# Two-layer transformer backbone with windowed and context attention, MLPs, spatial gating

A Trainium2 kernel in Tile, and a series of changes to it. Each change is traced through the code, then its result is given.

The kernel keeps 512 tokens resident and streams the weights packed in `wall` through `Weights`, which splits each 1536-column unit into F32R high and low parts held in three slots during attention and read by three matmuls per product. The attention phase runs over eight head pairs: `a_steps` projects token tiles, `evict` writes them to `ss`, `raw` and `vv`, and `f_steps` normalises and transposes them into `q1`, `q2` and `kk`. `s_steps` computes scores and softmax into `pbuf`, and `v_steps` transposes these and multiplies them by `vv`. `weave` interleaves a main list of steps with a fill list, so the code order decides which tile is written before which. Data dependencies and slot releases order the engines, `InOrder` pins chosen engines to code order, and the output projection, two MLPs and a gating block follow.

## The inputs

The reference program's inputs, by name, type and shape:

~~~text
x: float32 [1, 512, 1024]
c: float32 [1, 1024]
ctx: float32 [1, 256, 1024]
c_ctx: float32 [1024]
ada_w: float32 [2, 1024, 6144]
ada_b: float32 [2, 6144]
norm1_g: float32 [2, 1024]
norm2_g: float32 [2, 1024]
mlp_w1: float32 [2, 1024, 4096]
mlp_w2: float32 [2, 4096, 1024]
na_w_qkv: float32 [1, 1024, 3072]
na_q_norm: float32 [1, 64]
na_k_norm: float32 [1, 64]
na_rpb: float32 [1, 16, 15, 31]
na_w_o: float32 [1, 1024, 1024]
sg_w_in: float32 [1, 1024, 6144]
sg_b_in: float32 [1, 6144]
sg_ln_g: float32 [1, 3072]
sg_ln_b: float32 [1, 3072]
sg_w_s: float32 [1, 24, 128, 128]
sg_b_s: float32 [1, 24, 128]
sg_w_o: float32 [1, 3072, 1024]
~~~

## The kernel

This version passes the check below.

~~~python
from contextlib import ExitStack
import numpy as np
import concourse.bass as bass
import concourse.tile as tile
from concourse import mybir
from concourse.masks import make_identity
from concourse._compat import with_exitstack
F32 = mybir.dt.float32
F32R = mybir.dt.float32r
AF = mybir.ActivationFunctionType
ALU = mybir.AluOpType
AX = mybir.AxisListType
PSUM = bass.MemoryType.PSUM
P = 128
D = 1024
KC = D // P
T = 512
TC = 256
NPAIR = 8
HID = 4096
SGH = 3072
NG = 24
EPS = 1e-6
UNIT = 1536
KOFF = (0, 1, 3, 4)
COL_N1 = (0, 16)
COL_N2 = (8, 24)
COL_ADAB = 32
COL_BINU = 128
COL_CC = 152
NCOLS = 168
SECTIONS = [("qkv", NPAIR * KC, 384), ("o", KC * NPAIR, P),
            ("1a0", 128, P), ("2a0", 128, P), ("1a1", 128, P), ("2a1", 128, P),
            ("v", 6 * KC, 512),
            ("u0", 48, P), ("s0", 48, P), ("u1", 48, P), ("s1", 48, P),
            ("u2", 48, P), ("s2", 48, P), ("u3", 48, P), ("s3", 48, P),
            ("1b0", 128, P), ("2b0", 128, P), ("1b1", 128, P), ("2b1", 128, P)]
COLUMNS = sum(n * w for _, n, w in SECTIONS)
class Weights:
    def __init__(self, nc, raw_pool, pool, wall, ahead=2):
        self.nc, self.raw_pool, self.pool, self.ahead, self.wall = nc, raw_pool, pool, ahead, wall
        self.first, self.width = {}, {}
        c = 0
        for key, n, w in SECTIONS:
            self.first[key], self.width[key] = c, w
            c += n * w
        self.tiles = {}
        self.raw = {}
        self.loaded = self.done = 0
        self.more, self.parts = None, 4
    def load(self, unit, note=lambda i: None):
        while self.loaded <= min(unit, self.wall.shape[0] - 1):
            raw = self.raw_pool.tile([P, UNIT], F32, tag="raw", bufs=2, name="raw")
            note(self.nc.sync.dma_start(out=raw, in_=self.wall[self.loaded]))
            self.raw[self.loaded] = raw
            self.loaded += 1
    def casts(self, act, vec):
        self.load(self.done)
        raw = self.raw.pop(self.done)
        pool = self.more if self.more is not None and self.done % 4 == 3 else self.pool
        hi = pool.tile([P, UNIT], F32R, tag="whi", name="whi")
        lo = pool.tile([P, UNIT], F32R, tag="wlo", name="wlo")
        self.tiles[self.done] = (hi, lo)
        self.done += 1
        def part(c):
            cs = slice(c, c + UNIT // self.parts)
            act.copy(out=hi[:, cs], in_=raw[:, cs])
            vec.tensor_tensor(out=lo[:, cs], in0=raw[:, cs], in1=hi[:, cs], op=ALU.subtract)
        return [lambda c=c: part(c) for c in range(0, UNIT, UNIT // self.parts)]
    def upto(self, unit):
        while self.done <= min(unit, self.wall.shape[0] - 1):
            for part in self.casts(self.nc.scalar, self.nc.vector):
                part()
    def get(self, key, i):
        w = self.width[key]
        u, c = divmod(self.first[key] + i * w, UNIT)
        assert c + w <= UNIT
        self.upto(u + self.ahead - 1)
        hi, lo = self.tiles[u]
        return hi[:, c:c + w], lo[:, c:c + w]
@with_exitstack
def backbone_kernel(ctx: ExitStack, tc: tile.TileContext, x0T, xT, cols, ada0, ada1, qknorm, bias_t,
                    wall, wsT, bs, binv, lngb, out):
    nc = tc.nc
    vec, act, pe, pool = nc.vector, nc.scalar, nc.tensor, nc.gpsimd
    const = ctx.enter_context(tc.tile_pool(name="const", bufs=1))
    raw_pool = ctx.enter_context(tc.tile_pool(name="rawp", bufs=2))
    hp = ctx.enter_context(tc.tile_pool(name="hp", bufs=1))
    ps = ctx.enter_context(tc.tile_pool(name="ps", bufs=1, space=PSUM))
    def bank(tag, bufs):
        return ps.tile([P, 512], F32, tag=tag, bufs=bufs, name="ps_" + tag)
    def mm():
        return bank("mm", 3)
    W = Weights(nc, raw_pool, ctx.enter_context(tc.tile_pool(name="wa", bufs=3)), wall)
    ident = const.tile([P, P], F32, name="ident")
    make_identity(nc, ident)
    ones = const.tile([P, P], F32, name="ones")
    vec.memset(ones, 1.0)
    eps = const.tile([P, 1], F32, name="eps")
    vec.memset(eps, EPS)
    col = const.tile([P, NCOLS], F32, name="col")
    mod = const.tile([P, 96], F32, name="mod")
    modc = const.tile([P, 16], F32, name="modc")
    A1 = [const.tile([P, KC], F32, name=f"A1_{l}") for l in range(2)]
    A2 = [const.tile([P, KC], F32, name=f"A2_{l}") for l in range(2)]
    A1c = const.tile([P, KC], F32, name="A1c")
    def mcol(l, v, kc):
        i = (l * 6 + v) * KC + kc
        return mod[:, i:i + 1]
    def mvec(l, v):
        i = (l * 6 + v) * KC
        return mod[:, i:i + KC]
    h_hi = [hp.tile([P, T], F32R, tag=f"hh{k}", name=f"hh{k}") for k in range(KC)]
    h_lo = [hp.tile([P, T], F32R, tag=f"hl{k}", name=f"hl{k}") for k in range(KC)]
    class Norm:
        def __init__(self, sp):
            self.sp = sp
            self.acc = sp.tile([P, T], F32, tag="acc", name="acc")
        def add(self, k, xk, c0, c1, eng):
            a = self.acc[:, c0:c1]
            if k == 0:
                act.activation(out=a, in_=xk[:, c0:c1], func=AF.Square)
            else:
                sq = self.sp.tile([P, c1 - c0], F32, tag=f"sq{c1 - c0}", name="sq")
                act.activation(out=sq, in_=xk[:, c0:c1], func=AF.Square)
                eng.tensor_tensor(out=a, in0=a, in1=sq, op=ALU.add)
        def finish(self, c0, c1):
            w = c1 - c0
            sps = bank("s", 2)
            pe.matmul(sps[:, :w], lhsT=ones, rhs=self.acc[:, c0:c1], start=True, stop=True)
            r = self.sp.tile([P, T], F32, tag="rstd", name="rstd")[:, c0:c1]
            act.activation(out=r, in_=sps[:, :w], func=AF.Sqrt, scale=1.0 / D, bias=eps)
            vec.reciprocal(out=r, in_=r)
            return r
    def modulated(sp, x, r, c0, c1, A, shift, hi, lo):
        for k in range(KC):
            t = sp.tile([P, T // 2], F32, tag="nt", bufs=3, name="nt")
            xk, hk, lk = x[k][:, c0:c1], hi[k][:, c0:c1], lo[k][:, c0:c1]
            if k % 3 == 1:
                pool.tensor_tensor(out=t, in0=xk, in1=r, op=ALU.mult)
                act.activation(out=t, in_=t, func=AF.Identity, scale=A[:, k:k + 1], bias=shift(k))
                act.copy(out=hk, in_=t)
                vec.tensor_tensor(out=lk, in0=t, in1=hk, op=ALU.subtract)
            else:
                vec.scalar_tensor_tensor(out=t, in0=xk, scalar=A[:, k:k + 1], in1=r, op0=ALU.mult, op1=ALU.mult)
                act.activation(out=hk, in_=t, func=AF.Identity, bias=shift(k))
                vec.scalar_tensor_tensor(out=lk, in0=t, scalar=shift(k), in1=hk, op0=ALU.add, op1=ALU.subtract)
    in_order = tc.keep_in_program_order
    class InOrder:
        def __init__(self, engine):
            self.engine = engine
        def __getattr__(self, name):
            f = getattr(self.engine, name)
            return lambda *a, **k: in_order(f(*a, **k))
    HALVES = ((0, T // 2), (T // 2, T))
    def products(o, terms, start, stop, shared=False, eng=pe):
        n = len(terms) * 3
        i = 0
        for (ah, al), (bh, bl) in terms:
            for a, b in ((ah, bh), (ah, bl), (al, bh)):
                eng.matmul(o, lhsT=a, rhs=b, start=start and i == 0, stop=stop and i == n - 1,
                           skip_group_check=shared)
                i += 1
    def qkv_products(o, t, w, k, begin=True, shared=False, eng=pe):
        if t < 4:
            s = slice(t * P, (t + 1) * P)
            products(o[:, :384], [((h_hi[k][:, s], h_lo[k][:, s]), w)], begin and k == 0, k == KC - 1,
                     eng=eng)
        else:
            s = slice((t - 4) * P, (t - 3) * P)
            products(o[:, :256], [((hc_hi[k][:, s], hc_lo[k][:, s]), (w[0][:, P:], w[1][:, P:]))],
                     begin and k == 0, k == KC - 1, shared, eng)
    act.dma_start(out=col, in_=cols)
    cb_pool = ExitStack()
    cbp = cb_pool.enter_context(tc.tile_pool(name="cbp", bufs=1, side="right"))
    cb = cbp.tile([P, D], F32, name="cb")
    gain = const.tile([P, 2, 64], F32, name="gain")
    kgain = const.tile([P, 64], F32, name="kgain")
    hc_stack = ExitStack()
    hcp = hc_stack.enter_context(tc.tile_pool(name="hcp", bufs=1))
    hc_hi = [hcp.tile([P, TC], F32R, name=f"hch{k}") for k in range(KC)]
    hc_lo = [hcp.tile([P, TC], F32R, name=f"hcl{k}") for k in range(KC)]
    def gains(o, scale, n0):
        vec.scalar_tensor_tensor(out=o, in0=scale, scalar=1.0, in1=col[:, n0:n0 + KC],
                                 op0=ALU.add, op1=ALU.mult)
    pre_stack = ExitStack()
    pre = pre_stack.enter_context(tc.tile_pool(name="pre", bufs=1))
    cc = pre.tile([P, KC, 32], F32, name="cc")
    vec.memset(cc, 0.0)
    act.activation(out=cc[:, :, :2], in_=col[:, COL_CC:COL_CC + 16].rearrange("p (k i) -> p k i", i=2), func=AF.Silu)
    o0 = [mm(), mm(), mm(), bank("o", 1)]
    oc = bank("t", 2)
    o0 += [oc[:, :256], oc[:, 256:]]
    with pre_stack:
        x0l = pre.tile([P, KC, T], F32, name="x0l")
        x0c = pre.tile([P, KC, TC], F32, name="x0c")
        rl = pre.tile([P, T], F32, name="rl")
        rc = pre.tile([P, TC], F32, name="rc")
        junk = pre.tile([P, 1], F32, name="junk")
        x0 = [x0l[:, :, :TC], x0l[:, :, TC:], x0c]
        pe_, vec_, act_ = InOrder(pe), InOrder(vec), InOrder(act)
        def squares(i):
            sq = pre.tile([P, KC, TC], F32, tag="psq", bufs=2, name="psq")
            for ks in (slice(0, KC // 2), slice(KC // 2, KC)):
                act_.activation(out=sq[:, ks], in_=x0[i][:, ks], func=AF.Square)
            return sq
        def fold(sq):
            h = KC // 2
            vec_.tensor_tensor(out=sq[:, :h], in0=sq[:, :h], in1=sq[:, h:], op=ALU.add)
        def total(sq, n):
            sps = bank("s", 2)
            for k in range(n):
                pe_.matmul(sps[:, :TC], lhsT=ones, rhs=sq[:, k], start=k == 0, stop=k == n - 1)
            return sps[:, :TC]
        def root(total, rr):
            act_.activation(out=rr, in_=total, func=AF.Sqrt, scale=1.0 / D, bias=eps)
            vec_.reciprocal(out=rr, in_=rr)
        def ada_load(g):
            aw = []
            for k in range(0, KC, 4):
                a = pre.tile([P, 4, 2, 256], F32, tag="aw", bufs=6, name="aw")
                for j in range(4):
                    src = ada0[k + j].rearrange("p (s c) -> p s c", s=2)[:, :, g * 256:(g + 1) * 256]
                    in_order(nc.sync.dma_start(out=a[:, j], in_=src))
                aw.append(a)
            return aw
        def ada_rows(g, aw):
            r = bank("s", 2)
            for k in range(KC):
                for n in range(4):
                    ns = slice(32 * n, 32 * n + 32)
                    pe_.matmul(r[ns, :P], lhsT=cc[:, k], rhs=aw[k // 4][:, k % 4, n // 2, (n % 2) * P:(n % 2 + 1) * P],
                              start=k == 0, stop=k == KC - 1, tile_position=(0, 32 * n))
            row = pre.tile([P, P], F32, tag="row", bufs=2, name="row")
            act_.copy(out=row, in_=r[:, :P])
            return row
        def ada_cols(g, row):
            tp = bank("t", 2)
            pe_.transpose(tp[:, :P], row, ident)
            tpv = tp[:, :P].rearrange("p (s c i) -> p s c i", s=2, c=2)
            def two(ap):
                return ap.rearrange("p (s c) -> p s c", s=2)[:, :, 2 * g:2 * g + 2]
            gs = slice(2 * g, 2 * g + 2)
            for m, A, i in ((mod[:, 0:16], A1[0], 0), (modc, A1c, 1)):
                vec_.tensor_tensor(out=two(m), in0=tpv[:, :, :, i], in1=two(col[:, COL_ADAB:COL_ADAB + 16]), op=ALU.add)
                vec_.scalar_tensor_tensor(out=A[:, gs], in0=m[:, KC + 2 * g:KC + 2 * g + 2], scalar=1.0,
                                         in1=col[:, COL_N1[0] + 2 * g:COL_N1[0] + 2 * g + 2],
                                         op0=ALU.add, op1=ALU.mult)
        lat = (x0l, rl, h_hi, h_lo, A1[0], mod)
        con = (x0c, rc, hc_hi, hc_lo, A1c, modc)
        def chunks(g, tokens, first=(), then=()):
            xs, rr, hi, lo, A, B = tokens
            ks = (2 * g, 2 * g + 1)
            ts = [pre.tile([P, T], F32, tag="h32", bufs=3, name="h32")[:, :rr.shape[-1]] for k in ks]
            for step in first:
                step()
            for k, t in zip(ks, ts):
                vec_.scalar_tensor_tensor(out=t, in0=xs[:, k], scalar=A[:, k:k + 1], in1=rr, op0=ALU.mult, op1=ALU.mult)
                act_.activation(out=hi[k], in_=t, func=AF.Identity, bias=B[:, k:k + 1])
            for k, t in zip(ks, ts):
                vec_.scalar_tensor_tensor(out=lo[k], in0=t, scalar=B[:, k:k + 1], in1=hi[k], op0=ALU.add, op1=ALU.subtract)
            for step in then:
                step()
        def lat_products(k, ts=range(4)):
            for t in ts:
                qkv_products(o0[t], t, W.get("qkv", k), k, eng=pe_)
        def con_products(g):
            for k in (2 * g, 2 * g + 1):
                for t in (4, 5):
                    qkv_products(o0[t], t, W.get("qkv", k), k, begin=t != 5, shared=True, eng=pe_)
        W.ahead = 1
        act_.activation(out=junk, in_=eps, func=AF.Sqrt)
        in_order(nc.sync.dma_start(out=x0[0], in_=x0T[0]))
        in_order(nc.sync.dma_start(out=x0[1], in_=x0T[1]))
        aw = [ada_load(0)]
        W.load(0, in_order)
        aw.append(ada_load(1))
        in_order(nc.sync.dma_start(out=x0[2], in_=x0T[2]))
        W.load(1, in_order)
        aw.append(ada_load(2))
        aw.append(ada_load(3))
        for n in range(2):
            o = bank("s", 2)
            for i in range(4):
                pe_.matmul(o[:, i * P:(i + 1) * P], lhsT=cc[:, 4 * n + i, 0:1].broadcast_to([P, P]), rhs=ident,
                           start=True, stop=True)
            act_.copy(out=cb[:, n * 512:(n + 1) * 512], in_=o)
        sa = squares(0)
        ta = total(sa, KC)
        sb = squares(1)
        fold(sb)
        tb = total(sb, KC // 2)
        root(ta, rl[:, :TC])
        root(tb, rl[:, TC:])
        row = ada_rows(0, aw[0])
        cast = W.casts(act_, vec_)
        cast[0]()
        ada_cols(0, row)
        chunks(0, lat, (), cast[1:])
        sc = squares(2)
        fold(sc)
        lat_products(0)
        row = ada_rows(1, aw[1])
        lat_products(1, range(2))
        ada_cols(1, row)
        lat_products(1, range(2, 4))
        chunks(1, lat)
        tc_ = total(sc, KC // 2)
        root(tc_, rc)
        cast = W.casts(act_, vec_)
        for step in cast:
            step()
        lat_products(2)
        chunks(0, con)
        row = ada_rows(2, aw[2])
        lat_products(3, range(2))
        ada_cols(2, row)
        lat_products(3, range(2, 4))
        chunks(1, con)
        con_products(0)
        chunks(2, lat)
        con_products(1)
        lat_products(4)
        row = ada_rows(3, aw[3])
        chunks(2, con)
        lat_products(5, range(2))
        ada_cols(3, row)
        lat_products(5, range(2, 4))
        con_products(2)
        chunks(3, lat)
        lat_products(6)
        for step in W.casts(act_, vec_):
            step()
        lat_products(7)
        chunks(3, con)
        con_products(3)
        for step in W.casts(act_, vec_):
            step()
        W.ahead = 2
        act.dma_start(out=gain[:, 0], in_=qknorm[0].partition_broadcast(P))
        act.dma_start(out=gain[:, 1], in_=qknorm[0].partition_broadcast(P))
        act.dma_start(out=kgain, in_=qknorm[1].partition_broadcast(P))
        vec.tensor_scalar(out=kgain, in0=kgain, scalar1=0.125, scalar2=None, op0=ALU.mult)
        vec.tensor_tensor(out=gain, in0=gain, in1=kgain.unsqueeze(1).broadcast_to([P, 2, 64]), op=ALU.mult)
    ap_stack = ExitStack()
    otp = ap_stack.enter_context(tc.tile_pool(name="otp", bufs=1, side="right", reuse_waits="tile"))
    OT = [otp.tile([P, T], F32, tag=f"ot{p}", name=f"ot{p}") for p in range(NPAIR - 1)]
    at_stack = ExitStack()
    aq = at_stack.enter_context(tc.tile_pool(name="aq", bufs=1, reuse_waits="tile"))
    at = at_stack.enter_context(tc.tile_pool(name="at", bufs=1, reuse_waits="tile"))
    def ada_block(i):
        idx = 16 + i
        a = cbp.tile([P, D], F32, tag="adaraw", name="adaraw")
        nc.sync.dma_start(out=a, in_=ada1[i])
        vec.tensor_tensor_reduce(out=a, in0=a, in1=cb, scale=1.0, scalar=0.0, op0=ALU.mult, op1=ALU.add,
                                 accum_out=mod[:, idx:idx + 1])
        if idx % KC == KC - 1:
            s = idx - KC + 1
            vec.tensor_tensor(out=mod[:, s:s + KC], in0=mod[:, s:s + KC],
                              in1=col[:, COL_ADAB + s:COL_ADAB + s + KC], op=ALU.add)
            l, v = divmod(idx // KC, 6)
            if v == 1:
                gains(A1[l], mvec(l, 1), COL_N1[l])
            if v == 4:
                gains(A2[l], mvec(l, 4), COL_N2[l])
    NPB = 8
    NV = [3, 3, 3, 3, 3, 3]
    vv = [[at.tile([P, 256], F32R, name=f"vv{b}_{t}") for b in range(NV[t])] for t in range(6)]
    pbuf = [at.tile([P, 640], F32, name=f"pb{i}") for i in range(NPB)]
    for b in pbuf:
        pool.memset(b.rearrange("p (s k) -> p s k", s=2)[:, :, :64], 0.0)
    bt = at.tile([P, 5, 256], F32, name="bt")
    pool.memset(bt[:, 4], 0.0)
    pairs = {}
    pe_ = InOrder(pe)
    RAW_BUFS = (2, 1, 2)
    def evict(p, t, o):
        st = pairs.setdefault(p, {"raw": {}})
        if "ss" not in st:
            st["ss"] = aq.tile([P, 20], F32, tag="ss", bufs=2, name="ss")
        n, s0 = (256, t * 4) if t < 4 else (128, 16 + (t - 4) * 2)
        i = t // 2
        if i not in st["raw"]:
            st["raw"][i] = aq.tile([P, 2, n], F32, tag=f"raw{i}", bufs=RAW_BUFS[i], name=f"raw{i}")
        sq = aq.tile([P, 256], F32, tag="sqa", bufs=2, name="sqa")
        act.activation(out=sq[:, :n], in_=o[:, :n], func=AF.Square)
        act.copy(out=st["raw"][i][:, t % 2], in_=o[:, :n])
        ov = o[:, n:n + 128].rearrange("p (h d) -> p h d", h=2)
        vx = vv[t][p % NV[t]].rearrange("p (x d) -> p x d", d=64)
        vhv, vlv = vx[:, 0:4:3], vx[:, 1:3]
        act.copy(out=vhv, in_=ov)
        vec.tensor_tensor(out=vlv, in0=ov, in1=vhv, op=ALU.subtract)
        last = vec.reduce_sum(st["ss"][:, s0:s0 + n // 64], sq[:, :n].rearrange("p (h d) -> p h d", d=64),
                              axis=AX.X)
        if p > 0 and t < 4 and 4 * (p - 1) + t < 24:
            with tc.issue_after(last.ins):
                ada_block(4 * (p - 1) + t)
    def a_steps(p, ts):
        open_ = {}
        def step(t, k):
            if k == 0:
                open_[t] = mm()
            qkv_products(open_[t], t, W.get("qkv", p * KC + k), k, eng=pe_)
            if k == KC - 1:
                evict(p, t, open_[t])
        return [lambda t=t, k=k: step(t, k) for t in ts for k in range(KC)]
    def f_steps(p):
        def norm():
            st = pairs[p]
            ss, raw = st["ss"], st["raw"]
            act.activation(out=ss, in_=ss, func=AF.Sqrt, scale=1.0 / 64, bias=eps)
            vec.reciprocal(out=ss, in_=ss)
            for i, n in ((2, 4), (0, 8), (1, 8)):
                rv = raw[i].rearrange("p t (h d) -> p (t h) d", d=64)
                vec.tensor_tensor(out=rv, in0=rv, in1=ss[:, 8 * i:8 * i + n].unsqueeze(2).broadcast_to([P, n, 64]),
                                  op=ALU.mult)
            for r in (raw[0], raw[1]):
                pool.tensor_tensor(out=r[:, :, :P], in0=r[:, :, :P],
                                   in1=gain.rearrange("p h d -> p (h d)").unsqueeze(1).broadcast_to([P, 2, P]),
                                   op=ALU.mult)
        def split(srcs):
            tb = bank("t", 2)
            n = len(srcs) * P
            for i, s in enumerate(srcs):
                pe_.transpose(tb[:, i * P:(i + 1) * P], s, ident)
            hi = aq.tile([P, T], F32R, tag="th", bufs=2, name="th")[:, :n]
            lo = aq.tile([P, T], F32R, tag="tl", bufs=2, name="tl")[:, :n]
            act.copy(out=hi, in_=tb[:, :n])
            vec.tensor_tensor(out=lo, in0=tb[:, :n], in1=hi, op=ALU.subtract)
            return hi, lo
        def keys(context):
            if context:
                pairs[p]["qk"] = [[aq.tile([P, n], F32R, tag=f"{w}_{h}", name=f"{w}_{h}") for h in range(2)]
                                  for w, n in (("q1", T), ("q2", T), ("kk", 960))]
            raw, kk = pairs[p]["raw"], pairs[p]["qk"][2]
            cs = slice(T, T + TC) if context else slice(0, T)
            hi, lo = split([raw[2][:, t, :] for t in range(2)] if context else
                           [raw[t // 2][:, t % 2, P:] for t in range(4)])
            for h in range(2):
                s = slice(64 * h, 64 * h + 64)
                nc.sync.dma_start(out=kk[h][:64, cs].bitcast(F32), in_=hi[s].bitcast(F32))
                nc.sync.dma_start(out=kk[h][64:, cs].bitcast(F32), in_=lo[s].bitcast(F32))
        def queries():
            raw, (q1, q2, _) = pairs[p]["raw"], pairs[p]["qk"]
            hi, lo = split([raw[t // 2][:, t % 2, :P] for t in range(4)])
            for h in range(2):
                s = slice(64 * h, 64 * h + 64)
                nc.sync.dma_start(out=q1[h][:64].bitcast(F32), in_=hi[s].bitcast(F32))
                nc.sync.dma_start(out=q1[h][64:].bitcast(F32), in_=lo[s].bitcast(F32))
                nc.sync.dma_start(out=q2[h][:64].bitcast(F32), in_=lo[s].bitcast(F32))
                nc.sync.dma_start(out=q2[h][64:].bitcast(F32), in_=hi[s].bitcast(F32))
        return [norm, lambda: keys(True), lambda: keys(False), queries]
    def both(kk, j):
        a = 64 * KOFF[j]
        if a == 0:
            return kk[:, :T + TC].rearrange("p (s k) -> p s k", k=256)[:, 0:3:2]
        return kk[:, a:a + 2 * (T - a)].rearrange("p (s k) -> p s k", s=2)[:, :, :256]
    def s_steps(n):
        p, h = divmod(n, 2)
        sm = []
        def step(j):
            q1, q2, kk = (a[h] for a in pairs[p]["qk"])
            if j == 0:
                nc.sync.dma_start(out=bt[:, :4], in_=bias_t[n])
                sm.append(at.tile([P, 3, 4], F32, tag="sm", bufs=2, name="sm"))
            m = sm[0]
            pb = pbuf[(4 * n + j) % NPB].rearrange("p (s k) -> p s k", s=2)[:, :, 64:]
            s = bank("s", 2)
            js = slice(j * P, (j + 1) * P)
            keys = both(kk, j)
            pe_.matmul(s, lhsT=q1[:, js], rhs=keys, start=True, stop=False)
            pe_.matmul(s, lhsT=q2[:, js], rhs=keys, start=False, stop=True)
            jc = slice(j, j + 1)
            vec.tensor_tensor_reduce(out=pb, in0=s.rearrange("p (s k) -> p s k", s=2), in1=bt[:, j:5:4 - j], scale=-1.0,
                                     scalar=3e38, op0=ALU.add, op1=ALU.min, accum_out=m[:, 0, jc])
            act.activation(out=pb, in_=pb, func=AF.Exp, scale=-1.0, bias=m[:, 0, jc], accum_out=m[:, 1, jc])
            if j == 3:
                vec.reciprocal(out=m[:, 2], in_=m[:, 1])
                for i in range(4):
                    pb = pbuf[(4 * n + i) % NPB]
                    pool.tensor_scalar(out=pb[:, 64:], in0=pb[:, 64:], scalar1=m[:, 2, i:i + 1], scalar2=0.0,
                                       op0=ALU.mult, op1=ALU.add)
        return [lambda j=j: step(j) for j in range(4)]
    KEY_TILES = ((4, [(j, 384) for j in range(4)]), (5, [(j, 512) for j in range(4)]),
                 (0, [(0, 64), (1, 0)]), (1, [(0, 192), (1, 128), (2, 0)]),
                 (2, [(1, 256), (2, 128), (3, 64)]), (3, [(2, 256), (3, 192)]))
    oh, ol = h_hi, h_lo
    def rowmajor(ap):
        return ap.rearrange("p (r g c) -> p g r c", r=8, g=8)
    def v_steps(n):
        p, h = divmod(n, 2)
        vs = slice(128 * h, 128 * h + 128)
        split, o = {}, []
        def turn(i):
            kt, blocks = KEY_TILES[i]
            tb = bank("t", 2)
            cs = slice(blocks[0][0] * P, (blocks[-1][0] + 1) * P)
            for j, c0 in blocks:
                pe_.transpose(tb[:, j * P:(j + 1) * P], pbuf[(4 * n + j) % NPB][:, c0:c0 + P], ident)
            ph = at.tile([P, T], F32R, tag="ph", bufs=2, name="ph")
            pl = at.tile([P, T], F32R, tag="pl", bufs=2, name="pl")
            act.copy(out=ph[:, cs], in_=tb[:, cs])
            vec.tensor_tensor(out=pl[:, cs], in0=tb[:, cs], in1=ph[:, cs], op=ALU.subtract)
            split[i] = ph[:, cs], pl[:, cs], cs
        def multiply(i):
            if i == 0:
                o.append(bank("o", 1))
            kt = KEY_TILES[i][0]
            ph, pl, cs = split[i]
            for a, part in enumerate((ph, pl)):
                pe_.matmul(o[0][:, cs], lhsT=vv[kt][p % NV[kt]][:, vs], rhs=part, start=i == 0 and a == 0,
                           stop=i == 5 and a == 1)
        def grid(ap):
            return ap.rearrange("p (g r c) -> p g r c", g=8, r=8)
        def finish():
            main, other = slice(64 * h, 64 * h + 64), slice(64 - 64 * h, 128 - 64 * h)
            side = at.tile([P, T], F32, tag="side", bufs=1, name="side")[main]
            act.copy(out=side, in_=o[0][other])
            if p < NPAIR - 1:
                vec.tensor_tensor(out=rowmajor(OT[p][main]), in0=grid(o[0][main]), in1=grid(side), op=ALU.add)
            else:
                vec.tensor_tensor(out=side, in0=o[0][main], in1=side, op=ALU.add)
                act.copy(out=rowmajor(oh[p][main]), in_=grid(side))
                vec.tensor_tensor(out=rowmajor(ol[p][main]), in0=grid(side), in1=rowmajor(oh[p][main]), op=ALU.subtract)
        def step(i):
            if i > 1:
                multiply(i - 2)
            if i < 6:
                turn(i)
            if i == 7:
                finish()
        return [lambda i=i: step(i) for i in range(8)]
    def weave(main, fill):
        for i, e in enumerate(main):
            e()
            for f in fill[i * len(fill) // len(main):(i + 1) * len(fill) // len(main)]:
                f()
    def order(names, **steps):
        return [steps[n[0]][int(n[1:])] for n in names.split() if int(n[1:]) < len(steps[n[0]])]
    def o_halves(k):
        act.copy(out=oh[k], in_=OT[k])
        vec.tensor_tensor(out=ol[k], in0=OT[k], in1=oh[k], op=ALU.subtract)
    o_open = {}
    def o_steps(ms, ks):
        def step(m, k):
            if k == 0:
                o_open[m] = mm() if m < 3 else bank("s", 2)
            products(o_open[m], [(W.get("o", m * NPAIR + k), (oh[k], ol[k]))], k == 0, k == NPAIR - 1, eng=pe_)
        return [lambda m=m, k=k: step(m, k) for k in ks for m in ms]
    for t in range(6):
        evict(0, t, o0[t])
    f = f_steps(0)
    f[0]()
    a = a_steps(1, (0, 1, 4))
    weave([lambda: None, f[1], f[2], f[3]], a[:12] + a[12:])
    for p in range(NPAIR):
        s = s_steps(2 * p)
        v = v_steps(2 * p - 1) if p else []
        if p + 1 < NPAIR:
            fill = a_steps(p + 1, (5, 2, 3))
        else:
            fill = o_steps(range(3), range(2, 5))
        weave(order("s0 v0 v1 s1 v2 s2 v3 v4 s3 v5 v6 v7", s=s, v=v), fill)
        s = s_steps(2 * p + 1)
        v = v_steps(2 * p)
        if p + 1 < NPAIR:
            f = f_steps(p + 1)
            if p + 2 < NPAIR:
                fill = a_steps(p + 2, (0, 1, 4))
            else:
                for k in range(6):
                    o_halves(k)
                fill = o_steps(range(3), range(2))
            weave(order("f0 s0 v0 v1 s1 f1 v2 s2 v3 f2 v4 s3 v5 f3 v6 v7", s=s, v=v, f=f), fill)
        else:
            o_halves(6)
            weave(order("s0 s1 v0 v1 s2 s3 v2 v3 v4 v5 v6 v7", s=s, v=v), o_steps(range(3), range(5, 7)))
    W.ahead = 1
    weave(v_steps(2 * NPAIR - 1), o_steps((3,), range(7)))
    for f in o_steps(range(4), (7,)):
        f()
    W.ahead = 2
    at_stack.close()
    hc_stack.close()
    W.more = ctx.enter_context(tc.tile_pool(name="wb", bufs=1, reuse_waits="tile"))
    banks = [3]
    def mm():
        i = banks[0] % 6
        banks[0] += 1
        return bank(*(("mm", 3), ("mm", 3), ("mm", 3), ("t", 2), ("t", 2), ("o", 1))[i])
    xp = ctx.enter_context(tc.tile_pool(name="xp", bufs=1, reuse_waits="tile"))
    xall = xp.tile([P, KC, T], F32, name="xall")
    for i in range(2):
        ks = slice(i * KC // 2, (i + 1) * KC // 2)
        nc.sync.dma_start(out=xall[:, ks], in_=xT[:, ks])
    x = [xall[:, k] for k in range(KC)]
    def normed(nm, A, shift):
        def go(c0, c1):
            r = nm.finish(c0, c1)
            modulated(xp, x, r, c0, c1, A, shift, h_hi, h_lo)
        return go
    def residual(sec, K, hi, lo, gate, opened=(), tail=0, nm=None, then=None, dst=None):
        def wts(m):
            return [W.get(sec, m * K + k) for k in range(K)]
        def update(m, o, c0, c1, eng):
            vec.scalar_tensor_tensor(out=x[m][:, c0:c1], in0=o[:, c0:c1], scalar=gate(m), in1=x[m][:, c0:c1],
                                     op0=ALU.mult, op1=ALU.add)
            if nm is not None:
                nm.add(m, x[m], c0, c1, eng)
            if dst is not None:
                act.dma_start(out=dst[m][:, c0:c1], in_=x[m][:, c0:c1])
        for m in opened:
            update(m, opened[m], 0, T, pool)
        for m in range(len(opened), KC - tail):
            o = mm()
            w = wts(m)
            products(o, [(w[k], (hi[k], lo[k])) for k in range(K)], True, True)
            update(m, o, 0, T, pool)
        if tail:
            ms = range(KC - tail, KC)
            w = {m: wts(m) for m in ms}
            o = {m: mm() for m in ms}
            for c0, c1 in HALVES:
                for m in ms:
                    products(o[m][:, c0:c1], [(w[m][k], (hi[k][:, c0:c1], lo[k][:, c0:c1])) for k in range(K)],
                             True, True)
                    update(m, o[m], c0, c1, vec)
                if then is not None:
                    then(c0, c1)
    nm = Norm(xp)
    residual("o", NPAIR, oh, ol, lambda m: mcol(0, 2, m), o_open, tail=3, nm=nm,
             then=normed(nm, A2[0], lambda k: mcol(0, 3, k)))
    ap_stack.close()
    def mlp(l, s, ada_from, ada_to, nm, then, dst):
        with tc.tile_pool(name=f"mlp{l}", bufs=1, reuse_waits="tile") as sp:
            nxt = ada_from
            for half in range(2):
                hh, hl = [], []
                sec = f"1{s}{half}"
                def hidden(m, o):
                    r = sp.tile([P, T], F32, tag="relu", bufs=2, name="relu")
                    act.activation(out=r, in_=o, func=AF.Relu)
                    vec.scalar_tensor_tensor(out=r, in0=o, scalar=0.0, in1=r, op0=ALU.max, op1=ALU.mult)
                    a = sp.tile([P, T], F32R, tag=f"mh{m}", name=f"mh{m}")
                    b = sp.tile([P, T], F32R, tag=f"ml{m}", name=f"ml{m}")
                    act.copy(out=a, in_=r)
                    last = vec.tensor_tensor(out=b, in0=r, in1=a, op=ALU.subtract)
                    hh.append(a), hl.append(b)
                    return last
                lead = 4 if half == 0 else 0
                w = [[W.get(sec, m * KC + k) for k in range(KC)] for m in range(lead)]
                o = [mm() for m in range(lead)]
                if lead:
                    for c0, c1 in HALVES:
                        for k in range(KC):
                            for m in range(lead):
                                products(o[m][:, c0:c1], [(w[m][k], (h_hi[k][:, c0:c1], h_lo[k][:, c0:c1]))],
                                         k == 0, k == KC - 1)
                for m in range(16):
                    if m < lead:
                        om = o[m]
                    else:
                        wm = [W.get(sec, m * KC + k) for k in range(KC)]
                        om = mm()
                        products(om, [(wm[k], (h_hi[k], h_lo[k])) for k in range(KC)], True, True)
                    last = hidden(m, om)
                    for _ in range(2):
                        if nxt < ada_to:
                            with tc.issue_after(last.ins):
                                ada_block(nxt)
                            nxt += 1
                fin = half == 1
                residual(f"2{s}{half}", 16, hh, hl, lambda m: mcol(l, 5, m), tail=2 if fin else 0,
                         nm=nm if fin else None, then=then if fin else None, dst=dst if fin else None)
    nm = Norm(xp)
    mlp(0, "a", 24, 80, nm, normed(nm, A1[1], lambda k: mcol(1, 0, k)), None)
    cb_pool.close()
    with tc.tile_pool(name="sg", bufs=1, reuse_waits="tile") as sp:
        v = sp.tile([P, 4, SGH], F32, name="v")
        stats = [sp.tile([P, 6, 6], F32, name=f"st{n}") for n in range(4)]
        mv = sp.tile([P, 4, 2], F32, name="mv")
        rs = sp.tile([P, 4], F32, name="rs")
        for b in range(6):
            w = [W.get("v", b * KC + k) for k in range(KC)]
            bb = sp.tile([P, 512], F32, tag="bc", bufs=2, name="bc")
            act.dma_start(out=bb, in_=binv[b].partition_broadcast(P))
            for n in range(4):
                ns = slice(n * P, (n + 1) * P)
                o = mm()
                products(o, [((h_hi[k][:, ns], h_lo[k][:, ns]), w[k]) for k in range(KC)], True, True)
                vs = v[:, n, b * 512:(b + 1) * 512]
                vec.tensor_tensor(out=vs, in0=o, in1=bb, op=ALU.add)
                act.activation(out=vs, in_=vs, func=AF.Gelu)
                vec.bn_stats(out=stats[n][:, b], in_=vs)
        for n in range(4):
            vec.bn_aggr(out=mv[:, n], in_=stats[n])
        act.activation(out=rs, in_=mv[:, :, 1], func=AF.Sqrt, bias=eps)
        vec.reciprocal(out=rs, in_=rs)
        nmr = sp.tile([P, 4], F32, name="nmr")
        vec.scalar_tensor_tensor(out=nmr, in0=mv[:, :, 0], scalar=-1.0, in1=rs, op0=ALU.mult, op1=ALU.mult)
        def layer_norm(b):
            gl = sp.tile([P, 512], F32, tag="bc", bufs=2, name="bc")
            act.dma_start(out=gl, in_=lngb[b].partition_broadcast(P))
            gb, lb = gl[:, :256], gl[:, 256:]
            vs = v[:, :, b * 256:(b + 1) * 256]
            for n in range(4):
                act.activation(out=vs[:, n], in_=vs[:, n], func=AF.Identity, scale=rs[:, n:n + 1],
                               bias=nmr[:, n:n + 1])
            vec.tensor_tensor(out=vs, in0=vs, in1=gb.unsqueeze(1).broadcast_to([P, 4, 256]), op=ALU.mult)
            (vec if b == 0 else pool).tensor_tensor(out=vs, in0=vs, in1=lb.unsqueeze(1).broadcast_to([P, 4, 256]), op=ALU.add)
        layer_norm(0)
        nm = Norm(xp)
        for part in range(4):
            gh, gl = [], []
            for i in range(6):
                g = part * 6 + i
                if g % 2 == 0 and g < NG - 2:
                    layer_norm(g // 2 + 1)
                bsb = sp.tile([P, P], F32, tag="bsb", bufs=2, name="bsb")
                act.dma_start(out=bsb, in_=bs[g].partition_broadcast(P))
                ws = sp.tile([P, P], F32, tag="ws", bufs=2, name="ws")
                act.dma_start(out=ws, in_=wsT[g])
                o = mm()
                w = [W.get(f"u{part}", i * KC + k) for k in range(KC)]
                products(o, [(w[k], (h_hi[k], h_lo[k])) for k in range(KC)], True, True)
                u = sp.tile([P, T], F32, tag="u", bufs=3, name="u")
                act.activation(out=u, in_=o, func=AF.Gelu, bias=col[:, COL_BINU + g:COL_BINU + g + 1])
                s = bank("s", 2)
                for n in range(4):
                    pe.matmul(s[:, n * P:(n + 1) * P], lhsT=v[:, n, g * P:(g + 1) * P], rhs=ws,
                              start=True, stop=True)
                gt = sp.tile([P, T], F32, tag="gt", bufs=1, name="gt")
                vec.tensor_tensor(out=gt.rearrange("p (n t) -> p n t", n=4),
                                  in0=s.rearrange("p (n t) -> p n t", n=4),
                                  in1=bsb.unsqueeze(1).broadcast_to([P, 4, P]), op=ALU.add)
                vec.tensor_tensor(out=u, in0=u, in1=gt, op=ALU.mult)
                a = sp.tile([P, T], F32R, tag=f"gh{i}", name=f"gh{i}")
                b = sp.tile([P, T], F32R, tag=f"gl{i}", name=f"gl{i}")
                act.copy(out=a, in_=u)
                vec.tensor_tensor(out=b, in0=u, in1=a, op=ALU.subtract)
                gh.append(a), gl.append(b)
            fin = part == 3
            residual(f"s{part}", 6, gh, gl, lambda m: mcol(1, 2, m), tail=5 if fin else 0,
                     nm=nm if fin else None,
                     then=normed(nm, A2[1], lambda k: mcol(1, 3, k)) if fin else None)
    mlp(1, "b", 80, 80, None, None, out)
def _token_order():
    t = np.arange(T).reshape(8, 8, 8)
    return t.transpose(1, 0, 2).reshape(-1)
def _stationary(w):
    k, m = w.shape
    return w.reshape(k // P, P, m // P, P).transpose(2, 0, 1, 3).reshape(-1, P, P)
def _wall(f):
    p = {"qkv": f["na_w_qkv"][0].reshape(KC, P, 3, NPAIR, P).transpose(3, 0, 1, 2, 4).reshape(-1, P, 384),
         "o": _stationary(f["na_w_o"][0])}
    for l, s in ((0, "a"), (1, "b")):
        for h in range(2):
            cut = slice(h * HID // 2, (h + 1) * HID // 2)
            p[f"1{s}{h}"] = _stationary(f["mlp_w1"][l][:, cut])
            p[f"2{s}{h}"] = _stationary(f["mlp_w2"][l][cut])
    win = f["sg_w_in"][0]
    p["v"] = win[:, SGH:].reshape(KC, P, 6, 512).transpose(2, 0, 1, 3).reshape(-1, P, 512)
    for t in range(4):
        cut = slice(t * SGH // 4, (t + 1) * SGH // 4)
        p[f"u{t}"] = _stationary(win[:, cut])
        p[f"s{t}"] = _stationary(f["sg_w_o"][0][cut])
    flat = np.concatenate([p[k].transpose(1, 0, 2).reshape(P, -1) for k, _, _ in SECTIONS], 1)
    pad = -COLUMNS % UNIT
    flat = np.concatenate([flat, np.zeros((P, pad), flat.dtype)], 1)
    return flat.reshape(P, -1, UNIT).transpose(1, 0, 2)
def _bias(rpb):
    j = np.arange(4)[:, None, None]
    qt = np.arange(P)[None, :, None]
    kt = np.arange(256)[None, None, :]
    qcol = 16 * j + 8 * (qt // 64) + qt % 8
    qrow = (qt // 8) % 8
    kcol = 8 * (np.array(KOFF)[:, None, None] + kt // 64) + kt % 8
    krow = (kt // 8) % 8
    w0 = np.clip(qcol - 8, 0, 48)
    valid = (kcol >= w0) & (kcol < w0 + 16)
    rr = np.broadcast_to(krow - qrow + 7, valid.shape)
    cr = np.clip(kcol - qcol + 15, 0, 30)
    b = rpb[:, rr, cr]
    b = np.where(valid[None], b, np.float32(-1e30)).astype(rpb.dtype, copy=False)
    return b.transpose(0, 2, 1, 3)
def _arrange(i):
    f = {k: np.asarray(v) for k, v in i.items()}
    order = _token_order()
    a = {}
    xk = f["x"][0].T.reshape(KC, P, T)
    a["xT"] = xk.transpose(1, 0, 2)
    x0 = xk[:, :, order]
    a["ctxT"] = f["ctx"][0].T.reshape(KC, P, TC)
    a["x0T"] = np.stack([v.transpose(1, 0, 2) for v in (x0[:, :, :TC], x0[:, :, TC:], a.pop("ctxT"))], 0)
    def colv(v):
        return v.reshape(-1, P).T
    a["cols"] = np.concatenate(
        [colv(f["norm1_g"][0]), colv(f["norm2_g"][0]), colv(f["norm1_g"][1]), colv(f["norm2_g"][1]),
         colv(f["ada_b"].reshape(-1)), colv(f["sg_b_in"][0, :SGH]),
         np.stack([colv(f["c"][0]), colv(f["c_ctx"])], -1).reshape(P, 16)], 1)
    a["ada0"] = f["ada_w"][0, :, :2 * D].reshape(KC, P, 2 * D)
    rest = np.concatenate([f["ada_w"][0, :, 2 * D:], f["ada_w"][1]], 1)
    a["ada1"] = rest.T.reshape(-1, P, D)
    a["qknorm"] = np.concatenate([f["na_q_norm"], f["na_k_norm"]], 0)
    a["bias_t"] = _bias(f["na_rpb"][0])
    a["wall"] = _wall(f)
    a["wsT"] = f["sg_w_s"][0].transpose(0, 2, 1)
    a["bs"] = f["sg_b_s"][0]
    a["binv"] = f["sg_b_in"][0, SGH:].reshape(6, 512)
    a["lngb"] = np.concatenate([f["sg_ln_g"][0].reshape(12, 256), f["sg_ln_b"][0].reshape(12, 256)], 1)
    return {k: np.ascontiguousarray(v) for k, v in a.items()}
_ORDER = ["x0T", "xT", "cols", "ada0", "ada1", "qknorm", "bias_t", "wall", "wsT", "bs", "binv", "lngb"]
def kernel(**inputs):
    import concourse.bacc as _bacc
    from concourse.bass_utils import run_bass_kernel_spmd as _run
    arrays = _arrange(inputs)
    nc = _bacc.Bacc("TRN2", target_bir_lowering=False, num_devices=1)
    args = [nc.dram_tensor(k, arrays[k].shape, mybir.dt.from_np(arrays[k].dtype), kind="ExternalInput").ap()
            for k in _ORDER]
    args.append(nc.dram_tensor("out", (KC, P, T), F32, kind="ExternalOutput").ap())
    with tile.TileContext(nc) as tc:
        backbone_kernel(tc, *args)
    r = _run(nc, [arrays], core_ids=[0])
    got = np.asarray(r.results[0]["out"]).reshape(D, T)
    return np.ascontiguousarray(got.T)[None]
~~~

## The check

Each version is built for the chip and then run in the instruction-level simulator with its race detector on. The run must end, and the outputs must be finite and agree with the reference within bounds. A version can fail by a data race (a PSUM bank conflict among them), a semaphore race, a deadlock, NaN or inf, wrong values, a read of memory that it has not written, or a refusal by the build. The simulator fills memory that was never written with NaN and refuses most reads of bytes that still belong to an earlier tile. Tile gives a tile its slot at its first write; tiles of one tag take their slots in the order in which the code first writes them, while other ready work may be reordered; a deadlock over slots is found when the kernel is built.

## Change 1, to the kernel above

~~~diff
--- before.py
+++ after.py
@@ -556,22 +556,24 @@
     for p in range(NPAIR):
         s = s_steps(2 * p)
         v = v_steps(2 * p - 1) if p else []
-        if p + 1 < NPAIR:
-            fill = a_steps(p + 1, (5, 2, 3))
+        f = f_steps(p + 1) if p + 1 < NPAIR else []
+        if p + 2 < NPAIR:
+            fill = a_steps(p + 1, (3,)) + a_steps(p + 2, (0, 1))
+        elif p + 1 < NPAIR:
+            fill = a_steps(p + 1, (3,))
         else:
             fill = o_steps(range(3), range(2, 5))
-        weave(order("s0 v0 v1 s1 v2 s2 v3 v4 s3 v5 v6 v7", s=s, v=v), fill)
+        weave(order("s0 v0 v1 s1 v2 f0 v3 s2 v4 s3 f1 v5 v6 v7", s=s, v=v, f=f), fill)
         s = s_steps(2 * p + 1)
         v = v_steps(2 * p)
         if p + 1 < NPAIR:
-            f = f_steps(p + 1)
             if p + 2 < NPAIR:
-                fill = a_steps(p + 2, (0, 1, 4))
+                fill = a_steps(p + 2, (4, 5, 2))
             else:
                 for k in range(6):
                     o_halves(k)
                 fill = o_steps(range(3), range(2))
-            weave(order("f0 s0 v0 v1 s1 f1 v2 s2 v3 f2 v4 s3 v5 f3 v6 v7", s=s, v=v, f=f), fill)
+            weave(order("s0 f2 v0 v1 s1 f3 v2 v3 s2 v4 s3 v5 v6 v7", s=s, v=v, f=f), fill)
         else:
             o_halves(6)
             weave(order("s0 s1 v0 v1 s2 s3 v2 v3 v4 v5 v6 v7", s=s, v=v), o_steps(range(3), range(5, 7)))
~~~

The change runs projection steps further ahead, with `norm` and `keys(True)` of the next pair in the first weave and `keys(False)` and `queries` in the second. Two things are to be checked: whether every pair has all six `t` evicted before its `norm`, and whether the `th`, `tl` and `kk_1` slots can be freed in the new order without a cycle.

The prologue still runs `a_steps(1, (0, 1, 4))`. For `p = 0` the first fill is `a_steps(p + 1, (3,)) + a_steps(p + 2, (0, 1))`, and the second, `a_steps(p + 2, (4, 5, 2))`, serves pair 2. Pair 1 is evicted only for `t` 0, 1, 4 and 3, which fills `ss` columns 0:8, 16:18 and 12:16. With `v` empty the main list is s0 s1 f0 s2 s3 f1. So `norm` of pair 1 comes third, and its first instruction reads and rewrites all 20 columns of `ss`. Columns 8:12 and 18:20 have no writer in this tile; `aq` opens after the `pre` pool has closed, so they can still be an earlier tile's bytes.

In the second weave `keys(True)` and `keys(False)` hold both `th` and both `tl` slots until `kk_1` is free. `queries` waits in one of two `t` banks while the turns use the other. The s2 and s3 matmuls need none of these, so s3 releases `kk_1` and no cycle forms.

For `p = 6` only 5*8//14 = 2 fill steps precede `norm` of pair 7, ahead of `evict(7, 3)`. Pair 1 is met first, at `p = 0`.

Verdict: it reads memory that it has not written, or goes out of bounds.

Result: the version read memory that it had not written, or went out of bounds.

~~~text
RuntimeError: Attempt to read data for sbuf tensor ss_816 (id: 156) accessed memory that's potentially conflicting with
  - cc_132 (line 188, id: 52)
~~~

## Change 2, to the kernel above

~~~diff
--- before.py
+++ after.py
@@ -371,8 +371,9 @@
         pool.memset(b.rearrange("p (s k) -> p s k", s=2)[:, :, :64], 0.0)
     bt = at.tile([P, 5, 256], F32, name="bt")
     pool.memset(bt[:, 4], 0.0)
+    ADA = (0, 6, 3, 3, 3, 3, 3, 3, 0, 0, 0, 0)
     pairs = {}
-    pe_ = InOrder(pe)
+    pe_ = pe
     RAW_BUFS = (2, 1, 2)
     def evict(p, t, o):
         st = pairs.setdefault(p, {"raw": {}})
@@ -392,9 +393,9 @@
         vec.tensor_tensor(out=vlv, in0=ov, in1=vhv, op=ALU.subtract)
         last = vec.reduce_sum(st["ss"][:, s0:s0 + n // 64], sq[:, :n].rearrange("p (h d) -> p h d", d=64),
                               axis=AX.X)
-        if p > 0 and t < 4 and 4 * (p - 1) + t < 24:
+        if t < ADA[p]:
             with tc.issue_after(last.ins):
-                ada_block(4 * (p - 1) + t)
+                ada_block(sum(ADA[:p]) + t)
     def a_steps(p, ts):
         open_ = {}
         def step(t, k):
@@ -473,10 +474,13 @@
             jc = slice(j, j + 1)
             vec.tensor_tensor_reduce(out=pb, in0=s.rearrange("p (s k) -> p s k", s=2), in1=bt[:, j:5:4 - j], scale=-1.0,
                                      scalar=3e38, op0=ALU.add, op1=ALU.min, accum_out=m[:, 0, jc])
-            act.activation(out=pb, in_=pb, func=AF.Exp, scale=-1.0, bias=m[:, 0, jc], accum_out=m[:, 1, jc])
-            if j == 3:
-                vec.reciprocal(out=m[:, 2], in_=m[:, 1])
-                for i in range(4):
+            last = act.activation(out=pb, in_=pb, func=AF.Exp, scale=-1.0, bias=m[:, 0, jc], accum_out=m[:, 1, jc])
+            if p >= NPAIR - 2 and j < ADA[n - 4]:
+                with tc.issue_after(last.ins):
+                    ada_block(sum(ADA[:n - 4]) + j)
+            if j % 2:
+                vec.reciprocal(out=m[:, 2, j - 1:j + 1], in_=m[:, 1, j - 1:j + 1])
+                for i in (j - 1, j):
                     pb = pbuf[(4 * n + i) % NPB]
                     pool.tensor_scalar(out=pb[:, 64:], in0=pb[:, 64:], scalar1=m[:, 2, i:i + 1], scalar2=0.0,
                                        op0=ALU.mult, op1=ALU.add)
@@ -535,8 +539,6 @@
             e()
             for f in fill[i * len(fill) // len(main):(i + 1) * len(fill) // len(main)]:
                 f()
-    def order(names, **steps):
-        return [steps[n[0]][int(n[1:])] for n in names.split() if int(n[1:]) < len(steps[n[0]])]
     def o_halves(k):
         act.copy(out=oh[k], in_=OT[k])
         vec.tensor_tensor(out=ol[k], in0=OT[k], in1=oh[k], op=ALU.subtract)
@@ -560,7 +562,7 @@
             fill = a_steps(p + 1, (5, 2, 3))
         else:
             fill = o_steps(range(3), range(2, 5))
-        weave(order("s0 v0 v1 s1 v2 s2 v3 v4 s3 v5 v6 v7", s=s, v=v), fill)
+        weave(v[:2] + s[:2] + v[2:3] + s[2:] + v[3:], fill)
         s = s_steps(2 * p + 1)
         v = v_steps(2 * p)
         if p + 1 < NPAIR:
@@ -571,10 +573,10 @@
                 for k in range(6):
                     o_halves(k)
                 fill = o_steps(range(3), range(2))
-            weave(order("f0 s0 v0 v1 s1 f1 v2 s2 v3 f2 v4 s3 v5 f3 v6 v7", s=s, v=v, f=f), fill)
+            weave(f[:1] + s[:2] + v[:1] + s[2:] + v[1:2] + f[1:2] + v[2:3] + f[2:3] + v[3:4] + f[3:] + v[4:], fill)
         else:
             o_halves(6)
-            weave(order("s0 s1 v0 v1 s2 s3 v2 v3 v4 v5 v6 v7", s=s, v=v), o_steps(range(3), range(5, 7)))
+            weave(s[:2] + v[:1] + s[2:] + v[1:], o_steps(range(3), range(5, 7)))
     W.ahead = 1
     weave(v_steps(2 * NPAIR - 1), o_steps((3,), range(7)))
     for f in o_steps(range(4), (7,)):
~~~

The change lets attention matmuls be reordered, respreads the `ada_block` calls by the `ADA` table, normalises softmax rows two blocks at a time and reorders the weaves. Two things are to be checked: whether accumulation groups and PSUM slots stay correct with `pe_ = pe`, and whether `ADA` issues each of 24 blocks once, with eight `mod` columns written before their bias add.

Every `bank` tile is `[P, 512]` F32, 2 KiB per partition, so one whole bank; 3 `mm`, 2 `s`, 2 `t` and 1 `o` slots make eight. The Trainium skill, "PSUM — Partial Sum Buffer", states that a group's first matmul clears written-bits only in its own bank. Matmuls of one group write the same tile, so write-after-write dependencies keep their code order, and `KEY_TILES[0]` opens `o` over all 512 columns. Reordering acts only between banks. Slots pass on in code order after their readers, and `keys(True)` now follows all four s steps that read pair `p`'s `kk_1`.

`ADA` sums to 24, and each `evict` is called once. Pair 1 issues blocks 0, 1, 4, 5, 2, 3; pairs 2 to 7 issue three each, 6 to 23. The bias add fires at blocks 7, 15 and 23: pair 2 `t` 1, pair 5 `t` 0, pair 7 `t` 2. The other seven blocks of each group come from earlier evictions. The branch in `s_steps` reads `ADA[8]` to `ADA[11]`, all 0. Reciprocals at `j` 1 and 3 cover the four softmax blocks once.

Verdict: it passes the check.

Result: the version passed the check.

## Change 3, on top of change 2

~~~diff
--- before.py
+++ after.py
@@ -393,9 +393,9 @@
         vec.tensor_tensor(out=vlv, in0=ov, in1=vhv, op=ALU.subtract)
         last = vec.reduce_sum(st["ss"][:, s0:s0 + n // 64], sq[:, :n].rearrange("p (h d) -> p h d", d=64),
                               axis=AX.X)
-        if t < ADA[p]:
+        if p > 0 and t < 4 and 4 * (p - 1) + t < 24:
             with tc.issue_after(last.ins):
-                ada_block(sum(ADA[:p]) + t)
+                ada_block(4 * (p - 1) + t)
     def a_steps(p, ts):
         open_ = {}
         def step(t, k):
@@ -553,8 +553,8 @@
         evict(0, t, o0[t])
     f = f_steps(0)
     f[0]()
-    a = a_steps(1, (0, 1, 4))
-    weave([lambda: None, f[1], f[2], f[3]], a[:12] + a[12:])
+    a = a_steps(1, (0, 1, 4, 5, 2))
+    weave([lambda: None, f[1], f[2], f[3]], a)
     for p in range(NPAIR):
         s = s_steps(2 * p)
         v = v_steps(2 * p - 1) if p else []
~~~

The change restores the earlier `ada_block` condition in `evict` and adds tiles 5 and 2 of pair 1 to the first weave, leaving the later fills as they are. Two things are to be checked: whether every repeated `evict` or `ada_block` leaves `ss`, `raw`, `vv` and `mod` with the right values, and whether the single `raw1` slot is free when pair 1 first writes it.

Pair 1 is now projected for 0, 1, 4, 5, 2 and then for 5, 2, 3 in the first weave of `p = 0`. The repeats find `ss` and `raw` in `pairs[1]`, so they rewrite the same tiles from the same `h_hi`, `hc_hi` and weight units 2 and 3, which stay resident because unit 5 is first requested by pair 2. `norm` of pair 1 opens the second weave, and `vv` index 1 is first read by `v_steps(2)`, so every reader follows both writes. In `evict`, pairs 1 to 6 with `t` 0 to 3 cover blocks 0 to 23. Block 2 runs twice, rewriting `mod` column 18 unbiased both times, since the bias add waits for block 7 at pair 2, `t` 3. The branch in `s_steps` still sees zeros in `ADA[8]` to `ADA[11]`.

The prologue weave has 40 fill steps, ten after each of four main steps. `evict(1, 2)` is step 39, after `f[3]`. The last readers of pair 0's `raw1` are the transposes of `keys(False)` and `queries`, `f[2]` and `f[3]`, so the one slot is released first.

Verdict: it passes the check.

Result: the version passed the check.

## Change 4, to the kernel above

~~~diff
--- before.py
+++ after.py
@@ -551,27 +551,29 @@
         evict(0, t, o0[t])
     f = f_steps(0)
     f[0]()
-    a = a_steps(1, (0, 1, 4))
-    weave([lambda: None, f[1], f[2], f[3]], a[:12] + a[12:])
+    a = a_steps(1, (0, 1, 4, 5, 2))
+    weave([lambda: None, f[1], f[2], f[3]], a)
     for p in range(NPAIR):
         s = s_steps(2 * p)
         v = v_steps(2 * p - 1) if p else []
-        if p + 1 < NPAIR:
-            fill = a_steps(p + 1, (5, 2, 3))
+        f = f_steps(p + 1) if p + 1 < NPAIR else []
+        if p + 2 < NPAIR:
+            fill = a_steps(p + 1, (3,)) + a_steps(p + 2, (0, 1))
+        elif p + 1 < NPAIR:
+            fill = a_steps(p + 1, (3,))
         else:
             fill = o_steps(range(3), range(2, 5))
-        weave(order("s0 v0 v1 s1 v2 s2 v3 v4 s3 v5 v6 v7", s=s, v=v), fill)
+        weave(order("s0 v0 v1 s1 v2 f0 v3 s2 v4 s3 f1 v5 v6 v7", s=s, v=v, f=f), fill)
         s = s_steps(2 * p + 1)
         v = v_steps(2 * p)
         if p + 1 < NPAIR:
-            f = f_steps(p + 1)
             if p + 2 < NPAIR:
-                fill = a_steps(p + 2, (0, 1, 4))
+                fill = a_steps(p + 2, (4, 5, 2))
             else:
                 for k in range(6):
                     o_halves(k)
                 fill = o_steps(range(3), range(2))
-            weave(order("f0 s0 v0 v1 s1 f1 v2 s2 v3 f2 v4 s3 v5 f3 v6 v7", s=s, v=v, f=f), fill)
+            weave(order("s0 f2 v0 v1 s1 f3 v2 v3 s2 v4 s3 v5 v6 v7", s=s, v=v, f=f), fill)
         else:
             o_halves(6)
             weave(order("s0 s1 v0 v1 s2 s3 v2 v3 v4 v5 v6 v7", s=s, v=v), o_steps(range(3), range(5, 7)))
~~~

The change prepares five tiles of pair 1 up front, runs later projections further ahead, and splits the next pair's `f_steps` across both weaves. Two things are to be checked: whether `evict(p + 1, 3)` precedes `norm` of that pair for every `p` that has a next pair, and whether the `th`, `tl` and `kk_1` slots can be freed in the new order without a cycle.

`evict(p + 1, 3)` is fill step 7, the last of `a_steps(p + 1, (3,))`. For `p = 0` the main list is s0 s1 f0 s2 s3 f1 with four fill steps after each, so it runs after s1 and before f0. For `p` 1 to 5 there are 24 fill steps over 14 main steps; f0 is index 5, and 5*24//14 = 8 steps precede it, enough. For `p = 6` the `elif` leaves 8 fill steps. Only 5*8//14 = 2 precede f0, and step 7 follows index 13. So `norm` of pair 7 reads all 20 columns of `ss` while columns 12:16, which `t = 3` writes, are still unwritten. `ss` has two slots shared by eight pairs, so these bytes belong to an earlier pair's `ss`.

At the second place `keys(True)` and `keys(False)` occupy both `th` and both `tl` slots until pair `p`'s `kk_1` is free, and `queries` waits holding one `t` bank. The s2 and s3 matmuls use the `s` banks and pair `p`'s tiles, and the turns use the other `t` bank. s3 is therefore reached, `kk_1` is released and no cycle closes. The read by `norm` of pair 7 fails.

Verdict: it reads memory that it has not written, or goes out of bounds.

Result: the version read memory that it had not written, or went out of bounds.

~~~text
RuntimeError: Attempt to read data for sbuf tensor ss_3404 (id: 478) accessed memory that's potentially conflicting with
  - ss_2478 (line 380, id: 358)
~~~
